# A change to a kernel

A Trainium2 kernel in Tile. Each change is traced through the code before it is run; then its result is given, and at the end why.

## The inputs

From the reference program:

~~~python
D_MODEL = 1024
BATCH = 1
SEQ = 1024
DEPTH = 1
HEAD_DIM = 64
BRANCH_WIDTH = D_MODEL // 2
A_GROUPS = ((128, 1), (512, 4), (2048, 16))
A_HEADS = BRANCH_WIDTH // HEAD_DIM
B_HEADS = BRANCH_WIDTH // HEAD_DIM
B_KV_HEADS = B_HEADS // 4
M_HEADS = 4
M_HEAD_DIM = BRANCH_WIDTH // M_HEADS
N_MEM = 256
GRID_W = 64
ROPE_THETA = 10000.0
Q_BLOCK = 128
NORM_EPS = 1e-6
NEG_INF = -1e30
N_BRANCHES = 3
A_QKV = 3 * len(A_GROUPS) * A_HEADS * HEAD_DIM
B_Q = B_HEADS * HEAD_DIM
B_KV = B_KV_HEADS * HEAD_DIM
M_Q = M_HEADS * M_HEAD_DIM
SPLIT_SIZES = (A_QKV, B_Q, B_KV, B_KV, M_Q, BRANCH_WIDTH, BRANCH_WIDTH, BRANCH_WIDTH, N_BRANCHES * D_MODEL)
IN_WIDTH = A_QKV + B_Q + 2 * B_KV + M_Q + 3 * BRANCH_WIDTH + N_BRANCHES * D_MODEL
kernel_name = 'hybrid_dilated_axial_memory_block'
_drawn_inputs = setup_inputs
def setup_inputs(seed: int = 0) -> dict:
    key = jax.random.key(seed)
    ks = jax.random.split(key, 16)
    nrm = jax.random.normal
    f32 = jnp.float32
    return {
        'x': nrm(ks[0], (BATCH, SEQ, D_MODEL), f32),
        'mem': nrm(ks[1], (BATCH, N_MEM, D_MODEL), f32),
        'g_pre': 1.0 + 0.05 * nrm(ks[2], (DEPTH, D_MODEL), f32),
        'w_in': nrm(ks[3], (DEPTH, D_MODEL, IN_WIDTH), f32) * D_MODEL ** -0.5,
        'b_merge': 0.1 * nrm(ks[4], (DEPTH, N_BRANCHES * D_MODEL), f32),
        'q_norm': 1.0 + 0.05 * nrm(ks[5], (DEPTH, HEAD_DIM), f32),
        'k_norm': 1.0 + 0.05 * nrm(ks[6], (DEPTH, HEAD_DIM), f32),
        'g_mem': 1.0 + 0.05 * nrm(ks[7], (DEPTH, D_MODEL), f32),
        'w_mem_kv': nrm(ks[8], (DEPTH, D_MODEL, 2 * M_Q), f32) * D_MODEL ** -0.5,
        'w_br_a': nrm(ks[9], (DEPTH, BRANCH_WIDTH, D_MODEL), f32) * BRANCH_WIDTH ** -0.5,
        'w_br_b': nrm(ks[10], (DEPTH, BRANCH_WIDTH, D_MODEL), f32) * BRANCH_WIDTH ** -0.5,
        'w_br_m': nrm(ks[11], (DEPTH, BRANCH_WIDTH, D_MODEL), f32) * BRANCH_WIDTH ** -0.5,
        'w_out': nrm(ks[12], (DEPTH, D_MODEL, D_MODEL), f32) * D_MODEL ** -0.5,
        'g_post': 1.0 + 0.05 * nrm(ks[13], (DEPTH, D_MODEL), f32),
    }
def setup_inputs(seed=0):
    import zlib
    import numpy as np
    out = dict(_drawn_inputs(seed))
    spreads = {}
    factors = {'q_norm': 10.486, 'k_norm': 3.782, 'g_mem': 8.0, 'w_br_a': 5.11}
    for name, (base, spread) in spreads.items():
        noise = np.random.default_rng([zlib.crc32(name.encode()), seed]).standard_normal(out[name].shape)
        drawn = base * np.exp(spread * noise) if base else spread * noise
        out[name] = __import__('jax').numpy.asarray(drawn.astype(out[name].dtype))
    for name, factor in factors.items():
        out[name] = (out[name] * factor).astype(out[name].dtype)
    return out
~~~

## The kernel

This version passes the check below. Parts that the changes do not touch are left out, as marked.

~~~python
from contextlib import ExitStack
import numpy as np
import concourse.bass as bass
import concourse.tile as tile
from concourse import mybir
from concourse._compat import with_exitstack
F32 = mybir.dt.float32
R = mybir.dt.float32r
AF = mybir.ActivationFunctionType
OP = mybir.AluOpType
AX = mybir.AxisListType
D = 1024
S = 1024
NT = 8
P = 128
EPS = 1e-6
HD = 64
DIL = (1, 4, 16)
C_ID, C_KM, C_GP, C_GM, C_BM, C_END = 0, 128, 130, 138, 146, 426
B_COS, B_SIN, B_QN, B_QS, B_KN, B_KS = 0, 512, 170, 234, 298, 362
M_SCALE = 128 ** -0.5
def key_blocks(g):
    if g == 2:
        return [(c, 128) for c in range(0, S, 128)]
    L = S // DIL[g]
    out = []
    for c0 in range(0, S, L):
        out.append((c0, 64))
        out += [(c0 + o, 128) for o in range(64, L - 64, 128)]
        out.append((c0 + L - 64, 64))
    return out
def window(g, T):
    if g == 2:
        return T * 128, T * 128 + 128, 256
    L = S // DIL[g]
    c0 = (T * 128) // L * L
    lo = max(T * 128 - 64, c0)
    hi = min(T * 128 + 192, c0 + L)
    return lo, hi, lo - (T * 128 - 64)
@with_exitstack
def block(ctx: ExitStack, tc: tile.TileContext, x, xT, memT, cst, msk, bcst, tabA, gpost,
          wu, wb, wmem, wbr, wout, out):
    nc = tc.nc
    V, A, G, PE = nc.vector, nc.scalar, nc.gpsimd, nc.tensor
    const = ctx.enter_context(tc.tile_pool(name="const", bufs=1))
    hp = ctx.enter_context(tc.tile_pool(name="hp", bufs=16))
    wp = ctx.enter_context(tc.tile_pool(name="wp", bufs=2))
    ps = ctx.enter_context(tc.tile_pool(name="ps", bufs=1, space=bass.MemoryType.PSUM))
    dram = ctx.enter_context(tc.tile_pool(name="dram", bufs=1, space=bass.MemoryType.DRAM))
    def psd():
        return ps.tile([P, 512], F32, name="d", tag="d", bufs=2)
    bank = {}
    def phase_psum(name, s2=0, s1=0, t=0, o=0):
        assert 2 * s2 + s1 + t + o <= 6
        bank["n"] = (s2, s1, t, o)
        bank["pool"] = tc.tile_pool(name=name, bufs=1, space=bass.MemoryType.PSUM, reuse_waits="tile")
        bank["p"] = bank["pool"].__enter__()
    def end_psum():
        bank["pool"].__exit__(None, None, None)
    def pss():
        return bank["p"].tile([P, 2, 512], F32, name="sc", tag="s2", bufs=bank["n"][0])
    def pss1():
        return bank["p"].tile([P, 512], F32, name="s1", tag="s1", bufs=bank["n"][1])
    def pst():
        return bank["p"].tile([P, 4, 128], F32, name="tr", tag="t", bufs=bank["n"][2])
    def pso():
        return bank["p"].tile([P, 512], F32, name="ov", tag="o", bufs=bank["n"][3])
    phase_psum("ps_m", s1=3, t=2, o=1)
    cs = const.tile([P, C_END], F32, name="cs")
    nc.sync.dma_start(cs, cst)
    ident = cs[:, C_ID:C_ID + 128]
    ones = const.tile([P, 1], F32, name="ones")
    V.memset(ones, 1.0)
    mhalf = const.tile([P, 16], F32, name="mhalf")
    V.memset(mhalf, -0.5)
    hbm = const.tile([P, 24], F32, name="hbm")
    V.tensor_scalar(hbm, cs[:, C_BM:C_BM + 24], 0.5, None, op0=OP.mult)
    def split(dst_h, dst_l, src):
        A.activation(dst_h, src, AF.Copy)
        V.tensor_tensor(dst_l, src, dst_h.bitcast(F32), op=OP.subtract)
    def load_w(src, n=1024):
        raw = wp.tile([P, 1024], F32, name="wr", bufs=3)
        nc.sync.dma_start(raw[:, :n], src)
        wh = wp.tile([P, 1024], R, name="wh")
        wl = wp.tile([P, 1024], R, name="wl")
        split(wh[:, :n], wl[:, :n], raw[:, :n])
        k = n // 128
        return (wh[:, :n].rearrange("p (k f) -> p k f", k=k),
                wl[:, :n].rearrange("p (k f) -> p k f", k=k))
    def passes(out_ps, terms):
        n = len(terms)
        for i, (a, b) in enumerate(terms):
            PE.matmul(out_ps, a, b, start=i == 0, stop=i == n - 1)
    def rstd_of(dst, ssq, n, post=None):
        G.tensor_scalar(dst, ssq, 1.0 / n, EPS, op0=OP.mult, op1=OP.add)
        w = dst.shape[-1]
        G.tensor_tensor(dst, dst, mhalf[:, :w], op=OP.pow)
        if post is not None:
            G.tensor_scalar(dst, dst, post, None, op0=OP.mult)
    ctx.enter_context(tc.manual_schedule(engines={mybir.EngineType.PE}))
    hh = [hp.tile([P, S], R, name=f"hh{k}", tag="big") for k in range(8)]
    hl = [hp.tile([P, S], R, name=f"hl{k}", tag="big") for k in range(8)]
    def dense(w, half, dst):
        wh, wl = w
        t = slice(half * 512, half * 512 + 512)
        for k in range(8):
            PE.matmul(dst, wh[:, k, :], hh[k][:, t], start=k == 0, stop=False)
            yield 216
            PE.matmul(dst, wh[:, k, :], hl[k][:, t], start=False, stop=False)
            yield 216
            PE.matmul(dst, wl[:, k, :], hh[k][:, t], start=False, stop=k == 7)
            yield 216
    queue = []
    ready = {}
    def prepare(n):
        if n < len(queue) and n not in ready:
            ready[n] = queue[n][0]()
    done = [0]
    def run_items(count):
        for _ in range(count):
            n = done[0]
            prepare(n)
            prepare(n + 1)
            yield from queue[n][1](ready.pop(n))
            done[0] += 1
    def cost_items(count):
        return sum(q[2] for q in queue[done[0]:done[0] + count])
    def weave(count, att=None, att_cost=0.0, lead=1.0):
        dg = run_items(count)
        dc = cost_items(count)
        d = a = 0.0
        live_d, live_a = True, att is not None
        while live_d or live_a:
            if live_d and (not live_a or a / att_cost >= min(1.0, d / dc * lead)):
                try:
                    d += next(dg)
                except StopIteration:
                    live_d = False
                    d = 1e18
            else:
                try:
                    a += next(att)
                except StopIteration:
                    live_a = False
    UNIT = 48 * 216.0
    def add_unit(src, evac):
        def gen(w):
            for half in range(2):
                p = psd()
                yield from dense(w, half, p)
                evac(half, p)
        queue.append((lambda: load_w(src), gen, UNIT))
    fp = {}
    thd = dram.tile([24, P, S], F32, name="thd")
    spilled = set()
    def add_filler(j):
        spilled.add(j)
        def evac(half, p):
            th = fp["p"].tile([P, 512], F32, name="fth", bufs=2)
            A.activation(th, p, AF.Tanh, scale=0.5, bias=hbm[:, j:j + 1])
            nc.sync.dma_start(thd[j, :, half * 512:half * 512 + 512], th)
        add_unit(wu[U_M + j], evac)
    def add_gate(i, p_):
        def evac(half, p):
            th = fp["p"].tile([P, 512], F32, name="fth", bufs=2)
            A.activation(th, p, AF.Tanh, scale=0.5)
            V.scalar_tensor_tensor(th, th, 1.0, p, op0=OP.add, op1=OP.mult)
            nc.sync.dma_start(g2d[i, p_, :, half * 512:half * 512 + 512], th)
        add_unit(wu[U_G + 4 * i + p_], evac)
    g2d = dram.tile([3, 4, P, S], F32, name="g2d")
    od = dram.tile([3, 4, P, S], F32, name="od")
    std = dram.tile([4, 2, 3, 2, S], F32, name="std")
    wgd = dram.tile([4, 2, 3, S], F32, name="wgd")
    def pool(name, side="left"):
        p = tc.tile_pool(name=name, bufs=1, side=side, reuse_waits="tile")
        return p, p.__enter__()
    def close(p):
        p.__exit__(None, None, None)
    startp, st = pool("start")
    kvp, kvl = pool("kvl", "right")
    mlp, ml = pool("ml", "right")
    mbp, mb = pool("mb", "right")
    KS = kvl.tile([P, 2, S], R, name="KS")
    VS = kvl.tile([P, NT, 2, 128], R, name="VS")
    kmh = ml.tile([P, 4, 256], R, name="kmh")
    kml = ml.tile([P, 4, 256], R, name="kml")
    vmh = ml.tile([P, 2, 4, 128], R, name="vmh")
    vml = ml.tile([P, 2, 4, 128], R, name="vml")
    xk = [[None] * 8, [None] * 8]
    def load_x(e):
        for k in range(8):
            t = st.tile([P, 512], F32, name=f"xk{e}{k}")
            (nc.sync if k % 2 else nc.scalar).dma_start(t, xT[k, :, e * 512:e * 512 + 512])
            xk[e][k] = t
    def cols_of(pool_, acc, n):
        p = pst()
        for T in range(n):
            PE.transpose(p[:, T, :], acc[:, T * 128:T * 128 + 128], ident)
        col = pool_.tile([P, 4], F32, name="col", bufs=2)
        V.tensor_reduce(col[:, :n], p[:, :n], axis=AX.X, op=OP.add)
        rstd_of(col[:, :n], col[:, :n], D)
        return col
    def rows_of(col, n):
        p = pst()
        for T in range(n):
            PE.transpose(p[:, T, :], col[:, T:T + 1].to_broadcast([P, 128]), ident)
        return p[:, :n].rearrange("p a b -> p (a b)")
    accs_x = [st.tile([P, 512], F32, name=f"acc{e}") for e in range(2)]
    def x_sq(e, k):
        if k == 0:
            A.activation(accs_x[e], xk[e][k], AF.Square)
        else:
            sq = st.tile([P, 512], F32, name="sq", bufs=2)
            A.activation(sq, xk[e][k], AF.Square)
            (G if e else V).tensor_tensor(accs_x[e], accs_x[e], sq, op=OP.add)
    def x_halves(e, bc, also=None):
        t = slice(e * 512, e * 512 + 512)
        def scale(k):
            V.scalar_tensor_tensor(xk[e][k], xk[e][k], cs[:, C_GP + k:C_GP + k + 1], bc, op0=OP.mult, op1=OP.mult)
            A.activation(hh[k][:, t], xk[e][k], AF.Copy)
        for k in range(9):
            if k < 8:
                scale(k)
            if k > 0:
                j = k - 1
                (G if e and j % 2 else V).tensor_tensor(hl[j][:, t], xk[e][j], hh[j][:, t].bitcast(F32), op=OP.subtract)
                if also:
                    also(j)
    def fetch_wb(c0):
        raws = []
        for i in range(2):
            raw = wp.tile([P, 1024], F32, name="wr", bufs=3)
            rv = raw.rearrange("p (k f) -> p k f", k=4)
            nc.sync.dma_start(rv, wb[:, 4 * i:4 * i + 4, c0:c0 + 256])
            raws.append(rv)
        return raws
    def load_wb(c0, raws=None):
        raws = raws or fetch_wb(c0)
        th = mb.tile([P, 8, 256], R, name="wbh")
        tl = mb.tile([P, 8, 256], R, name="wbl")
        for i in range(2):
            split(th[:, 4 * i:4 * i + 4], tl[:, 4 * i:4 * i + 4], raws[i])
        return th, tl
    def proj_tok(w, T, dst):
        th, tl = w
        t = slice(T * 128, T * 128 + 128)
        for k in range(8):
            PE.matmul(dst, hh[k][:, t], th[:, k], start=k == 0, stop=False)
            yield 109
            PE.matmul(dst, hl[k][:, t], th[:, k], start=False, stop=False)
            yield 109
            PE.matmul(dst, hh[k][:, t], tl[:, k], start=False, stop=k == 7)
            yield 109
    def qk_norm_rope(p, nh, T, Ct, St, post, dst, E=G, between=None):
        w = nh * 64
        t1 = mb.tile([P, 256], F32, name="t1b", bufs=2)
        t2 = mb.tile([P, 256], F32, name="t2b", bufs=2)
        A.activation(t2[:, :w], p[:, :w], AF.Square)
        ss = mb.tile([P, 4], F32, name="ssb", bufs=2)
        V.tensor_reduce(ss[:, :nh], t2[:, :w].rearrange("p (h d) -> p h d", h=nh), axis=AX.X, op=OP.add)
        rstd_of(ss[:, :nh], ss[:, :nh], HD, post)
        pv = p[:, :w].rearrange("p (h d) -> p h d", h=nh)
        t1v = t1[:, :w].rearrange("p (h d) -> p h d", h=nh)
        t2v = t2[:, :w].rearrange("p (h d) -> p h d", h=nh)
        V.tensor_tensor(t1v, pv, Ct[:, T][:, None, :].to_broadcast([P, nh, 64]), op=OP.mult)
        for j in range(2):
            a, b = slice(32 * j, 32 * j + 32), slice(32 - 32 * j, 64 - 32 * j)
            V.tensor_tensor(t2v[:, :, a], pv[:, :, b], St[:, T, a][:, None, :].to_broadcast([P, nh, 32]), op=OP.mult)
        E.tensor_tensor(t1[:, :w], t1[:, :w], t2[:, :w], op=OP.add)
        if between:
            between()
        E.tensor_tensor(dst, t1v[:, :, None, :].to_broadcast([P, nh, 2, 64]),
                        ss[:, :nh, None, None].to_broadcast([P, nh, 2, 64]), op=OP.mult)
    late = []
    def kv_out(T, kn):
        tp = pst()
        for kv in range(2):
            PE.transpose(tp[:, kv, :], kn[:, kv].rearrange("p a b -> p (a b)"), ident)
        kd = KS[:, :, T * 128:T * 128 + 128]
        A.activation(kd, tp[:, 0:2, :], AF.Copy)
        V.tensor_tensor(kd[64:128], tp[64:128, 0:2, :], kd[64:128].bitcast(F32), op=OP.subtract)
    def b_kv(w):
        kns = []
        for T in range(NT):
            if T == 1:
                col = cols_of(st, accs_x[1], 4)
            if T == 2:
                x_halves(1, rows_of(col, 4))
            p = psd() if T % 2 else pss1()
            yield from proj_tok(w, T, p[:, 0:256])
            kn = mb.tile([P, 2, 2, 64], F32, name="kn", bufs=3)
            def v_out():
                vv = p[:, 128:256].rearrange("p (h d) -> p h d", h=2)
                A.activation(VS[:, T, :, 0:64], vv, AF.Copy)
                V.tensor_tensor(VS[:, T, :, 64:128], vv, VS[:, T, :, 0:64].bitcast(F32), op=OP.subtract)
            qk_norm_rope(p, 2, T, tabs["Ck"], tabs["Sk"], None, kn, V, v_out)
            kns.append(kn)
            if T > 1:
                kv_out(T - 2, kns[T - 2])
                yield 218
        late.append(lambda: kv_out(NT - 1, kns[NT - 1]))
        late.append(lambda: kv_out(NT - 2, kns[NT - 2]))
    def b_q(c, w):
        for T in range(NT):
            p = psd() if T % 2 else pss1()
            yield from proj_tok(w, T, p[:, 0:256])
            qk_norm_rope(p, 4, T, tabs["Cq"], tabs["Sq"], -0.125, QN[T][:, 4 * c:4 * c + 4])
    PROJ = 8 * 24 * 109.0
    load_x(0)
    wb0 = fetch_wb(512)
    bt = st.tile([P, 1024], F32, name="bt")
    nc.sync.dma_start(bt, bcst)
    load_x(1)
    queue.append((lambda: load_wb(512, wb0), b_kv, PROJ))
    add_gate(2, 0)
    ET = mybir.EngineType
    manual = tc.manual_schedule(engines={ET.Activation, ET.DVE, ET.Pool})
    manual.__enter__()
    for k in range(8):
        x_sq(0, k)
    col = cols_of(st, accs_x[0], 4)
    prepare(0)
    tabs = {}
    for nm, (src, gv) in dict(Ck=(B_COS, B_KN), Sk=(B_SIN, B_KS), Cq=(B_COS, B_QN), Sq=(B_SIN, B_QS)).items():
        t = (st if nm[1] == "k" else mb).tile([P, NT, 64], F32, name=nm)
        tabs[nm] = t
    def table(nm, src, gv):
        G.tensor_tensor(tabs[nm], bt[:, src:src + 512].rearrange("p (t d) -> p t d", t=NT),
                        cs[:, gv:gv + 64][:, None, :].to_broadcast([P, NT, 64]), op=OP.mult)
    table("Ck", B_COS, B_KN)
    table("Sk", B_SIN, B_KS)
    x_halves(0, rows_of(col, 4), lambda k: x_sq(1, k))
    table("Cq", B_COS, B_QN)
    table("Sq", B_SIN, B_QS)
    weave(1)
    manual.__exit__(None, None, None)
    close(startp)
    memp, st = pool("mem")
    fp["p"] = st
    mt = st.tile([P, 8, 256], F32, name="mt")
    for c in range(2):
        nc.sync.dma_start(mt[:, 4 * c:4 * c + 4], memT[:, 4 * c:4 * c + 4])
    mh = st.tile([P, 8, 256], R, name="mh")
    mlo = st.tile([P, 8, 256], R, name="mlo")
    for c in range(8):
        gcol = cs[:, C_GM + c:C_GM + c + 1]
        A.activation(mh[:, c], mt[:, c], AF.Copy, scale=gcol)
        V.scalar_tensor_tensor(mlo[:, c], mt[:, c], gcol, mh[:, c].bitcast(F32), op0=OP.mult, op1=OP.subtract)
    mbc = st.tile([P, 256], F32, name="mbc")
    A.activation(mt, mt, AF.Square)
    macc = st.tile([P, 256], F32, name="macc")
    V.tensor_reduce(macc, mt.rearrange("p k t -> p t k"), axis=AX.X, op=OP.add)
    def mem_norm():
        V.tensor_copy(mbc, rows_of(cols_of(st, macc, 2), 2))
    def kv_prep(u):
        raw = wp.tile([P, 1024], F32, name="wr", bufs=3)
        nc.sync.dma_start(raw, wmem[u])
        wh = wp.tile([P, 1024], R, name="wh")
        wl = wp.tile([P, 1024], R, name="wl")
        A.activation(wh, raw, AF.Copy)
        (G if u % 2 else V).tensor_tensor(wl, raw, wh.bitcast(F32), op=OP.subtract)
        return wh.rearrange("p (k f) -> p k f", k=8), wl.rearrange("p (k f) -> p k f", k=8)
    def kv_evac(u, p):
        t = st.tile([P, 256], F32, name="kvt", bufs=2)
        V.scalar_tensor_tensor(t, p[:, 0:256], -M_SCALE if u < 4 else 1.0, mbc, op0=OP.mult, op1=OP.mult)
        if u < 4:
            split(kmh[:, u], kml[:, u], t)
        else:
            def tail():
                tp = pst()
                for j in range(2):
                    PE.transpose(tp[:, j, :], t[:, j * 128:j * 128 + 128], ident)
                split(vmh[:, :, u - 4, :], vml[:, :, u - 4, :], tp[:, 0:2, :])
            late.append(tail)
    def add_kv(u):
        def gen(w):
            wh, wl = w
            p = psd()
            for k in range(8):
                for i, (a, b) in enumerate([(wh[:, k, :], mh[:, k]), (wh[:, k, :], mlo[:, k]), (wl[:, k, :], mh[:, k])]):
                    PE.matmul(p[:, 0:256], a, b, start=k == 0 and i == 0, stop=k == 7 and i == 2)
                    yield 109
                if k == 4 and late:
                    late.pop()()
            if u == 0:
                mem_norm()
            kv_evac(u, p)
        queue.append((lambda: kv_prep(u), gen, 24 * 109.0))
    MQ = {}
    def mq_unit(h):
        def evac(half, p):
            if half == 0:
                MQ[h] = (mt_.tile([P, S], R, name="mqh", bufs=1), mt_.tile([P, S], R, name="mql", bufs=1))
            qh, ql = MQ[h]
            t = slice(half * 512, half * 512 + 512)
            split(qh[:, t], ql[:, t], p)
            if late:
                late.pop()()
        add_unit(wu[U_MQ + h], evac)
    for u in range(8):
        add_kv(u)
# ... lines 402 to 405 left out
    QN = [ql_.tile([P, 8, 2, 64], F32, name=f"qn{T}") for T in range(NT)]
    mtp, mt_ = pool("mt")
    fp["p"] = mt_
    def m_att(h):
        qh, ql = MQ[h]
        for _ in range(4):
            yield 250
        st = {}
        def scores(n):
            sv = pss1().rearrange("p (t k) -> p t k", t=2)
            nm = mt_.tile([P, 2], F32, name="mnm", bufs=3)
            l = mt_.tile([P, 2], F32, name="mls", bufs=3)
            pm = mt_.tile([P, 2, 256], F32, name="pm", bufs=2)
            for j in range(2):
                t = slice((2 * n + j) * 128, (2 * n + j) * 128 + 128)
                passes(sv[:, j], [(qh[:, t], kmh[:, h]), (qh[:, t], kml[:, h]), (ql[:, t], kmh[:, h])])
            V.tensor_reduce(nm, sv, axis=AX.X, op=OP.min)
            for j in range(2):
                A.activation(pm[:, j], sv[:, j], AF.Exp, scale=-1.0, bias=nm[:, j:j + 1], accum_out=l[:, j:j + 1])
            rl = mt_.tile([P, 2], F32, name="mrl", bufs=4)
            V.reciprocal(rl, l)
            for j in range(2):
                V.tensor_scalar(pm[:, j], pm[:, j], rl[:, j:j + 1], None, op0=OP.mult)
            st[n] = pm
        def trans(n):
            pm = st[n]
            tp = pst().rearrange("p (k t) q -> p k t q", k=2)
            for kt in range(2):
                for j in range(2):
                    PE.transpose(tp[:, kt, j, :], pm[:, j, kt * 128:kt * 128 + 128], ident)
            ph = mt_.tile([P, 2, 256], R, name="mph", bufs=1)
            pl = mt_.tile([P, 2, 256], R, name="mpl", bufs=1)
            split(ph, pl, tp.rearrange("p k t q -> p k (t q)"))
            st[n] = (ph, pl)
        def pv(n):
            ph, pl = st.pop(n)
            o = pso()
            terms = []
            for kt in range(2):
                terms += [(vmh[:, kt, h], ph[:, kt]), (vmh[:, kt, h], pl[:, kt]), (vml[:, kt, h], ph[:, kt])]
            passes(o[:, 0:256], terms)
            om = mt_.tile([P, 256], F32, name="om", bufs=2)
            A.activation(om, o[:, 0:256], AF.Copy)
            nc.sync.dma_start(od[2, h, :, n * 256:n * 256 + 256], om)
        for n in range(7):
            if n < 4:
                scores(n)
            yield 654
            if 0 <= n - 2 < 4:
                trans(n - 2)
            yield 436
            if 0 <= n - 3 < 4:
                pv(n - 3)
            yield 654
    M_COST = 1000.0 + 7 * (654 * 2 + 436.0)
    queue.append((lambda: load_wb(0), lambda w: b_q(0, w), PROJ))
    mq_unit(1)
    queue.append((lambda: load_wb(256), lambda w: b_q(1, w), PROJ))
    mq_unit(2)
    mq_unit(3)
    add_gate(2, 1)
    weave(1)
    weave(2, m_att(0), M_COST, 1.2)
    weave(2, m_att(1), M_COST, 1.2)
    weave(1, m_att(2), M_COST, 1.0)
    weave(1, m_att(3), M_COST, 1.0)
    close(mtp)
    close(mbp)
# ... lines 474 to 476 left out
    with tc.tile_pool(name="ba", bufs=1, reuse_waits="tile") as ba:
        fp["p"] = ba
        QQ = {}
        def q_prep(T, c):
            if c == 0:
                QQ[T] = (ba.tile([P, 8, 128], R, name="QH", bufs=2), ba.tile([P, 8, 128], R, name="QL", bufs=2))
            QH, QL = QQ[T]
            tp = pst()
            for j in range(4):
                PE.transpose(tp[:, j, :], QN[T][:, 4 * c + j].rearrange("p a b -> p (a b)"), ident)
            split(QH[:, 4 * c:4 * c + 4], QL[:, 4 * c:4 * c + 4], tp)
        def b_att():
            st = {}
            def scores(i, x):
                T, kv = divmod(i, 2)
                j, c = divmod(x, 2)
                if x == 0:
                    st[i] = dict(P=[], l=ba.tile([P, 2, 4], F32, name="bl", bufs=2))
                d = st[i]
                QH, QL = QQ[T]
                h = kv * 4 + j
                if c == 0:
                    d["nm"] = ba.tile([P, 3], F32, name="bnm", bufs=4)
# ... lines 500 to 503 left out
                passes(s, [(QH[:, h], kc), (QL[:, h], kc)])
                V.tensor_reduce(nm[:, c:c + 1], s, axis=AX.X, op=OP.min)
                d["s"].append(s)
                if c == 1:
                    V.tensor_tensor(nm[:, 2:3], nm[:, 0:1], nm[:, 1:2], op=OP.min)
                    pp = ba.tile([P, S], F32, name="bp", bufs=8)
                    for e in range(2):
                        A.activation(pp[:, e * 512:e * 512 + 512], d["s"][e], AF.Exp, scale=-1.0, bias=nm[:, 2:3],
                                     accum_out=d["l"][:, e, j:j + 1])
                    d["P"].append(pp)
                    rl = ba.tile([P, 1], F32, name="brl", bufs=2)
                    V.tensor_tensor(rl, d["l"][:, 0, j:j + 1], d["l"][:, 1, j:j + 1], op=OP.add)
                    V.reciprocal(rl, rl)
                    (G if j < 2 else V).tensor_scalar(pp, pp, rl, None, op0=OP.mult)
            def trans(i, kt):
                d = st[i]
                tp = pst()
                for j in range(4):
                    PE.transpose(tp[:, j, :], d["P"][j][:, kt * 128:kt * 128 + 128], ident)
                ph = ba.tile([P, 512], R, name="bph", bufs=2)
                pl = ba.tile([P, 512], R, name="bpl", bufs=2)
                split(ph, pl, tp.rearrange("p a b -> p (a b)"))
                d[kt] = (ph, pl)
            def pv(i, kt):
                T, kv = divmod(i, 2)
                d = st[i]
                if kt == 0:
                    d["o"] = pso()
                o = d["o"]
                ph, pl = d[kt]
                PE.matmul(o, VS[:, kt, kv], ph, start=kt == 0, stop=False)
                PE.matmul(o, VS[:, kt, kv], pl, start=False, stop=kt == NT - 1)
                if kt == NT - 1:
                    ob = ba.tile([64, 4, 128], F32, name="obt", bufs=2)
                    obv = ob.rearrange("p a b -> p (a b)")
                    A.activation(obv, o[64:128], AF.Copy)
                    V.tensor_tensor(obv, obv, o[0:64], op=OP.add)
                    st.pop(i)
                    for j in range(4):
                        h = kv * 4 + j
                        nc.sync.dma_start(od[1, h // 2, (h % 2) * 64:(h % 2) * 64 + 64, T * 128:T * 128 + 128], ob[:, j])
            q_prep(0, 0)
            yield 436
            q_prep(0, 1)
            yield 436
            for _ in range(6):
                yield 300
            for n in range(8 * 16 + LAG_P):
                i, x = divmod(n, 8)
                m = n - LAG_T
                if 0 <= m < 128:
                    trans(*divmod(m, 8))
                    yield 436
                if n < 128:
                    scores(i, x)
                    yield 432
                    if i % 2 and i < 15 and x in (3, 5):
                        q_prep((i + 1) // 2, (x - 3) // 2)
                        yield 436
                m = n - LAG_P
                if 0 <= m < 128:
                    pv(*divmod(m, 8))
                    yield 432
        B_COST = 16 * (8 * 1300.0 + 464.0)
        ng = 0
        for i in (2, 1, 0):
            for p_ in range(4):
                if (i, p_) not in ((2, 0), (2, 1)):
                    add_gate(i, p_)
                    ng += 1
        for j in FILL_B:
            add_filler(j)
            ng += 1
        weave(ng, b_att(), B_COST, 1.0)
    close(qp)
    close(kvp)
    end_psum()
    phase_psum("ps_a", s1=2, t=2, o=2)
    cbp, cb = pool("cb", "right")
    with tc.tile_pool(name="aa", bufs=1, reuse_waits="tile") as aa:
        fp["p"] = aa
        mask = aa.tile([P, 384], F32, name="mask")
        nc.sync.dma_start(mask, msk)
        tab = aa.tile([P, 2, S], F32, name="tab")
        nc.sync.dma_start(tab, tabA)
        def class_view(ap, g):
            if g == 0:
                return ap
            return ap.rearrange("p (u r) -> p r u", r=DIL[g])
        def cls(ap, g):
            if g == 0:
                return ap
            return ap.rearrange("p (r u) -> p r u", r=DIL[g])
        OPS = {}
        def rope_half(o, half, p):
            t = slice(half * 512, half * 512 + 512)
            t2 = aa.tile([P, 512], F32, name="t2a", bufs=2)
            V.tensor_tensor(o[:, t], p, tab[:, 0, t], op=OP.mult)
            V.tensor_tensor(t2[0:64], p[64:128], tab[64:128, 1, t], op=OP.mult)
            V.tensor_tensor(t2[64:128], p[0:64], tab[0:64, 1, t], op=OP.mult)
            G.tensor_tensor(o[:, t], o[:, t], t2, op=OP.add)
        def add_a(p_, g):
            base = (p_ * 3 + g) * 3
            d = OPS[p_, g] = {}
            def q_evac(half, p):
                if half == 0:
                    d["rot"] = aa.tile([P, S], F32, name="rot", bufs=1)
                rope_half(d["rot"], half, p)
                if half == 1:
                    d["q"] = (aa.tile([P, S], R, name="aqh", bufs=2), aa.tile([P, S], R, name="aql", bufs=2))
                    split(cls(d["q"][0], g), cls(d["q"][1], g), class_view(d["rot"], g))
            def k_evac(half, p):
                if half == 0:
                    d["rot"] = aa.tile([P, S], F32, name="rot", bufs=1)
                rope_half(d["rot"], half, p)
                if half == 1:
                    kh = aa.tile([P, 2, S], R, name="akh", bufs=1)
                    kl = aa.tile([P, 2, S], R, name="akl", bufs=1)
                    ov = class_view(d["rot"], g)
                    for h in range(2):
                        mc = cs[:, C_KM + h:C_KM + h + 1]
                        A.activation(cls(kh[:, h], g), ov, AF.Copy, scale=mc)
                        V.scalar_tensor_tensor(cls(kl[:, h], g), ov, mc, cls(kh[:, h], g).bitcast(F32),
                                               op0=OP.mult, op1=OP.subtract)
                    d["k"] = (kh, kl)
            def v_evac(half, p):
                if half == 0:
                    d["vt"] = aa.tile([P, S], F32, name="vta", bufs=1)
                vt = d["vt"]
                n = S // DIL[g]
                if g == 0:
                    A.activation(vt[:, half * 512:half * 512 + 512], p, AF.Copy)
                else:
                    r = DIL[g]
                    A.activation(vt.rearrange("p (r u) -> p r u", r=r)[:, :, half * (n // 2):(half + 1) * (n // 2)],
                                 p.rearrange("p (u r) -> p r u", r=r), AF.Copy)
            add_unit(wu[base], q_evac)
            add_unit(wu[base + 1], k_evac)
            add_unit(wu[base + 2], v_evac)
        def a_att(p_, g):
            blocks = key_blocks(g)
            d = OPS.pop((p_, g))
            qh, ql = d["q"]
            kh, kl = d["k"]
            vt = d["vt"]
            for _ in range(4):
                yield 300
            vh = aa.tile([P, 12, 128], R, name="avh", bufs=1)
            vl = aa.tile([P, 12, 128], R, name="avl", bufs=1)
# ... lines 653 to 655 left out
            for lst in (full, part):
                for i0 in range(0, len(lst), 4):
                    grp = lst[i0:i0 + 4]
                    tp = pst()
                    n = blocks[grp[0]][1]
                    for j, b in enumerate(grp):
                        PE.transpose(tp[:n, j, :], vt[:, blocks[b][0]:blocks[b][0] + n], ident)
                    i1 = len(pos)
                    split(vh[:n, i1:i1 + len(grp)], vl[:n, i1:i1 + len(grp)], tp[:n, :len(grp)])
                    for b in grp:
                        pos[b] = len(pos)
                    yield 436
            og = cb.tile([P, S], F32, name="og", bufs=4)
            OG[p_, g] = og
            sts = cb.tile([P, 2, 2, NT], F32, name="sts", bufs=2)
            st = {}
            def scores(T):
# ... lines 673 to 677 left out
                pr = aa.tile([P, 2, 256], F32, name="pra", bufs=4)
                for h in range(2):
                    V.tensor_tensor_reduce(pr[:, h, :n], sv[:, h], mask[:, mo:mo + n], 1.0, 3.0e38, OP.add, OP.min,
                                           sts[:, h, 0, T:T + 1])
                    A.activation(pr[:, h, :n], pr[:, h, :n], AF.Exp, scale=-1.0, bias=sts[:, h, 0, T:T + 1],
# ... lines 683 to 685 left out
            def trans(T):
                lo, hi, mo = window(g, T)
                pr = st[T]
                kb = [(i, c - lo, m) for i, (c, m) in enumerate(blocks) if lo <= c < hi]
                assert sum(m for _, _, m in kb) == hi - lo
                fl = [b for b in kb if b[2] == 128]
                pt = [b for b in kb if b[2] == 64]
                tp = pst().rearrange("p (b h) q -> p b h q", h=2)
                ph = aa.tile([P, 2, 2, 128], R, name="aph", bufs=2)
                pl = aa.tile([P, 2, 2, 128], R, name="apl", bufs=2)
                for b, (i, c, m) in enumerate(fl + pt):
                    for h in range(2):
                        PE.transpose(tp[:m, b, h, :], pr[:, h, c:c + m], ident)
                nf = len(fl)
                split(ph[:, :nf], pl[:, :nf], tp[:, :nf])
                if pt:
                    split(ph[:64, nf:nf + len(pt)], pl[:64, nf:nf + len(pt)], tp[:64, nf:nf + len(pt)])
                st[T] = (ph, pl, fl + pt)
                return 218 * len(kb)
            def pv(T):
                ph, pl, kb = st.pop(T)
                T2, tt = divmod(T, 2)
                if tt == 0:
                    st["o"] = pso().rearrange("p (t h q) -> p t h q", t=2, h=2)
                ovp = st["o"]
                terms = []
                for b, (i, c, m) in enumerate(kb):
                    j = pos[i]
                    terms += [(vh[:m, j], ph[:m, b]), (vh[:m, j], pl[:m, b]), (vl[:m, j], ph[:m, b])]
                passes(ovp[:, tt], terms)
                if tt == 1:
                    for h in range(2):
                        hs = slice(h * 64, h * 64 + 64)
                        src = ovp[hs, :, h, :]
                        if g == 0:
                            dst = og[hs, T2 * 256:T2 * 256 + 256].rearrange("p (t q) -> p t q", t=2)
                        elif g == 1:
                            dst = og[hs].rearrange("p (u r) -> p r u", r=4)[:, T2].rearrange("p (t q) -> p t q", t=2)
                        else:
                            src = src.rearrange("p t (c u) -> p t c u", c=2)
                            dst = og[hs].rearrange("p (u r) -> p r u", r=16)[:, 4 * T2:4 * T2 + 4].rearrange(
                                "p (t c) u -> p t c u", t=2)
                        A.activation(dst, src, AF.Copy)
                return 327 * len(kb)
# ... lines 730 to 739 left out
            sr = cb.tile([32, 128], F32, name="sr", bufs=1)
# ... lines 741 to 760 left out
        OG = {}
        A_COST = (14500.0, 14000.0, 10000.0)
        def combine(p_, ogs):
            cpt = cb.tile([P, 3, 2, 16], F32, name="cpt", bufs=1)
            for h in range(2):
                nc.sync.dma_start(cpt[h * 64:h * 64 + 64], std[p_, h].rearrange("g s (i e) -> i g s e", e=16))
            mn = cb.tile([P, 16], F32, name="cmn", bufs=2)
            V.tensor_tensor(mn, cpt[:, 0, 0], cpt[:, 1, 0], op=OP.min)
            V.tensor_tensor(mn, mn, cpt[:, 2, 0], op=OP.min)
            eg = cb.tile([P, 3, 16], F32, name="ceg", bufs=1)
            V.tensor_tensor(eg, cpt[:, :, 0], mn[:, None, :].to_broadcast([P, 3, 16]), op=OP.subtract)
            A.activation(eg, eg, AF.Exp, scale=-1.0)
            dn = cb.tile([P, 3, 16], F32, name="cdn", bufs=1)
            V.tensor_tensor(dn, eg, cpt[:, :, 1], op=OP.mult)
            ds_ = cb.tile([P, 16], F32, name="cds", bufs=2)
# ... lines 776 to 781 left out
            for g in range(3):
                for e in range(2):
                    wgt = cb.tile([P, 512], F32, name="wgt", bufs=1)
# ... lines 785 to 808 left out
    with tc.tile_pool(name="mg", bufs=1, reuse_waits="tile") as mg:
        accs = [None] * 8
        def mg_unit(i, f):
            th = mg.tile([P, S], F32, name="th", bufs=3)
# ... lines 813 to 823 left out
        def y_unit(n, i, f, th, gh, gl):
# ... lines 825 to 833 left out
            if n == 0:
                accs[f] = mg.tile([P, S], F32, name=f"acc{f}")
# ... lines 836 to 839 left out
        def g_prep(i):
            gh, gl = [], []
            for k in range(4):
                ot = mg.tile([P, S], F32, name="ot", bufs=2)
                nc.sync.dma_start(ot, od[i, k])
                gt = mg.tile([P, S], F32, name="gt", bufs=2)
                nc.sync.dma_start(gt, g2d[i, k])
                V.scalar_tensor_tensor(ot, ot, 0.5, gt, op0=OP.mult, op1=OP.mult)
                a = mg.tile([P, S], R, name=f"gh{k}")
                b = mg.tile([P, S], R, name=f"gl{k}")
# ... lines 850 to 855 left out
        for m in range(len(steps) + 2):
# ... lines 857 to 859 left out
            if m >= 2:
                n, i, f = steps[m - 2]
                if f == 0:
                    if n == 0:
# ... lines 864 to 866 left out
                        fo = ctx.enter_context(tc.tile_pool(name="fo", bufs=1, side="right", reuse_waits="tile"))
# ... lines 868 to 870 left out
        gp = fo.tile([P, D], F32, name="gp")
        nc.sync.dma_start(gp, gpost)
        wo = []
        for k in range(8):
            raw = wp.tile([P, 1024], F32, name="wr", bufs=3)
            nc.sync.dma_start(raw, wout[k])
            a = hp.tile([P, D], R, name=f"woh{k}", tag="big")
            b = hp.tile([P, D], R, name=f"wol{k}", tag="big")
            split(a, b, raw)
            wo.append((a, b))
        for T in range(NT):
            t = slice(T * 128, T * 128 + 128)
            ah = wp.tile([P, 8, 128], R, name="wh")
            al = wp.tile([P, 8, 128], R, name="wl")
            for k in range(8):
                A.activation(ah[:, k], accs[k][:, t], AF.Copy, scale=0.5)
                V.scalar_tensor_tensor(al[:, k], accs[k][:, t], 0.5, ah[:, k].bitcast(F32), op0=OP.mult, op1=OP.subtract)
            s = pss()
            terms = [[], []]
            for k in range(8):
                for half in range(2):
                    c = slice(half * 512, half * 512 + 512)
                    terms[half] += [(ah[:, k], wo[k][0][:, c]), (ah[:, k], wo[k][1][:, c]), (al[:, k], wo[k][0][:, c])]
            order = [(h, j) for j in range(24) for h in range(2)] if T < NT - 1 else [(h, j) for h in range(2) for j in range(24)]
            for h, j in order:
                a, b = terms[h][j]
                PE.matmul(s[:, h], a, b, start=j == 0, stop=j == 23)
            sv = s.rearrange("p a b -> p (a b)")
            xt = fo.tile([P, D], F32, name="xt", bufs=1)
            nc.sync.dma_start(xt, x[t, :])
            res = fo.tile([P, D], F32, name="res", bufs=2)
            ss = fo.tile([P, 2], F32, name="fss", bufs=2)
            if T < NT - 1:
                A.activation(res, sv, AF.Square, accum_out=ss[:, 0:1])
                rstd_of(ss[:, 0:1], ss[:, 0:1], D)
                V.scalar_tensor_tensor(res, sv, ss[:, 0:1], gp, op0=OP.mult, op1=OP.mult)
                G.tensor_tensor(res, res, xt, op=OP.add)
                nc.sync.dma_start(out[t, :], res)
            else:
                for h in range(2):
                    A.activation(res[:, h * 512:h * 512 + 512], s[:, h], AF.Square, accum_out=ss[:, h:h + 1])
                V.tensor_tensor(ss[:, 0:1], ss[:, 0:1], ss[:, 1:2], op=OP.add)
                rstd_of(ss[:, 0:1], ss[:, 0:1], D)
                for h in range(2):
                    c = slice(h * 512, h * 512 + 512)
                    V.scalar_tensor_tensor(res[:, c], s[:, h], ss[:, 0:1], gp[:, c], op0=OP.mult, op1=OP.mult)
                    V.tensor_tensor(res[:, c], res[:, c], xt[:, c], op=OP.add)
                    (nc.sync if h else nc.scalar).dma_start(out[t, c], res[:, c])
    end_psum()
LAG_T, LAG_P = 10, 11
LA_T, LA_P = 2, 3
FILL_B = (7, 6, 5, 4, 15, 14)
FILL_A = (3, 13, 12)
U_G = 36
U_MQ = 48
U_M = 52
def layout(inp):
# ... lines 928 to 932 left out
    r['x'] = c(x)
    r['xT'] = c(x.T.reshape(8, P, S))
    r['memT'] = c(inp['mem'][0].T.reshape(8, P, 256).transpose(1, 0, 2))
    def unit(cols):
        return w[:, cols].reshape(8, P, 128).transpose(1, 0, 2)
    i32 = np.arange(32)
    pair = np.concatenate([i32, 64 + i32, 32 + i32, 96 + i32])
    units = []
    for p in range(4):
        for g in range(3):
            b = (g * 8 + 2 * p) * 64
            units.append(unit(b + pair))
            units.append(unit(1536 + b + pair))
            units.append(unit(3072 + b + np.arange(128)))
    for i in range(3):
        for p in range(4):
            units.append(unit(5888 + 512 * i + 128 * p + np.arange(128)))
    for h in range(4):
        units.append(unit(5376 + 128 * h + np.arange(128)))
    for j in range(24):
        units.append(unit(7424 + 128 * j + np.arange(128)))
    r['wu'] = c(np.stack(units)).reshape(len(units), P, 1024)
    i16 = np.arange(16)
    hp = np.concatenate([i16, 32 + i16, 16 + i16, 48 + i16])
# ... lines 957 to 978 left out
    def angles(pos, dr):
        half = dr // 2
        inv = np.power(f(10000.0), -np.arange(half, dtype=f) * f(2.0) / f(dr))
        a = pos.astype(f)[:, None] * inv[None, :]
        return np.cos(a), np.sin(a)
# ... lines 984 to 1005 left out
_ORDER = ['x', 'xT', 'memT', 'cst', 'msk', 'bcst', 'tabA', 'gpost', 'wu', 'wb', 'wmem', 'wbr', 'wout']
def kernel(**inputs):
# ... lines 1008 to 1013 left out
    for n in _ORDER:
        a = np.ascontiguousarray(arr[n])
        arrays[f"in_{n}"] = a
        args.append(nc.dram_tensor(f"in_{n}", a.shape, mybir.dt.from_np(a.dtype), kind="ExternalInput").ap())
    args.append(nc.dram_tensor("out_0", (S, D), F32, kind="ExternalOutput").ap())
# ... lines 1019 to 1023 left out
~~~

## The check

Each version is built for the chip and then run in the instruction-level simulator with its race detector on. The run must end, and the outputs must be finite and agree with the reference within bounds. A version can fail by a data race, a semaphore race, a deadlock, NaN or inf, wrong values, a read of memory that it has not written, or a refusal by the build. The simulator fills memory that was never written with NaN and refuses most reads of bytes that still belong to an earlier tile. Tile gives a tile its slot at its first write; tiles of one tag take their slots in the order in which the code first writes them, while other ready work may be reordered; a deadlock over slots is found when the kernel is built.

## Change 1, to the kernel above

~~~diff
--- before.py
+++ after.py
@@ -112,7 +112,10 @@
             yield 216
     queue = []
     ready = {}
+    early = {}
     def prepare(n):
+        if n == len(queue) and n in early and n not in ready:
+            ready[n] = early[n]()
         if n < len(queue) and n not in ready:
             ready[n] = queue[n][0]()
     done = [0]
@@ -120,7 +123,8 @@
         for _ in range(count):
             n = done[0]
             prepare(n)
-            prepare(n + 1)
+            if queue[n][1] is not b_kv:
+                prepare(n + 1)
             yield from queue[n][1](ready.pop(n))
             done[0] += 1
     def cost_items(count):
@@ -190,7 +194,7 @@
     def load_x(e):
         for k in range(8):
             t = st.tile([P, 512], F32, name=f"xk{e}{k}")
-            (nc.sync if k % 2 else nc.scalar).dma_start(t, xT[k, :, e * 512:e * 512 + 512])
+            nc.sync.dma_start(t, xT[k, :, e * 512:e * 512 + 512])
             xk[e][k] = t
     def cols_of(pool_, acc, n):
         p = pst()
@@ -282,24 +286,30 @@
     def b_kv(w):
         kns = []
         for T in range(NT):
-            if T == 1:
-                col = cols_of(st, accs_x[1], 4)
-            if T == 2:
+            if T == PREP_T:
+                prepare(done[0] + 1)
+            if T == 5:
+                table("Cq", B_COS, B_QN)
+                table("Sq", B_SIN, B_QS)
+            if T == X_T:
                 x_halves(1, rows_of(col, 4))
             p = psd() if T % 2 else pss1()
             yield from proj_tok(w, T, p[:, 0:256])
-            kn = mb.tile([P, 2, 2, 64], F32, name="kn", bufs=3)
+            if T == 0:
+                col = cols_of(st, accs_x[1], 4)
+            kn = mb.tile([P, 2, 2, 64], F32, name="kn", bufs=4)
             def v_out():
                 vv = p[:, 128:256].rearrange("p (h d) -> p h d", h=2)
                 A.activation(VS[:, T, :, 0:64], vv, AF.Copy)
                 V.tensor_tensor(VS[:, T, :, 64:128], vv, VS[:, T, :, 0:64].bitcast(F32), op=OP.subtract)
             qk_norm_rope(p, 2, T, tabs["Ck"], tabs["Sk"], None, kn, V, v_out)
             kns.append(kn)
-            if T > 1:
-                kv_out(T - 2, kns[T - 2])
+            if T > 2:
+                kv_out(T - 3, kns[T - 3])
                 yield 218
         late.append(lambda: kv_out(NT - 1, kns[NT - 1]))
         late.append(lambda: kv_out(NT - 2, kns[NT - 2]))
+        late.append(lambda: kv_out(NT - 3, kns[NT - 3]))
     def b_q(c, w):
         for T in range(NT):
             p = psd() if T % 2 else pss1()
@@ -330,8 +340,6 @@
     table("Ck", B_COS, B_KN)
     table("Sk", B_SIN, B_KS)
     x_halves(0, rows_of(col, 4), lambda k: x_sq(1, k))
-    table("Cq", B_COS, B_QN)
-    table("Sq", B_SIN, B_QS)
     weave(1)
     manual.__exit__(None, None, None)
     close(startp)
@@ -340,16 +348,17 @@
     mt = st.tile([P, 8, 256], F32, name="mt")
     for c in range(2):
         nc.sync.dma_start(mt[:, 4 * c:4 * c + 4], memT[:, 4 * c:4 * c + 4])
+    mbc = st.tile([P, 256], F32, name="mbc")
+    msq = st.tile([P, 8, 256], F32, name="msq")
+    A.activation(msq, mt, AF.Square)
+    macc = st.tile([P, 256], F32, name="macc")
+    V.tensor_reduce(macc, msq.rearrange("p k t -> p t k"), axis=AX.X, op=OP.add)
     mh = st.tile([P, 8, 256], R, name="mh")
     mlo = st.tile([P, 8, 256], R, name="mlo")
     for c in range(8):
         gcol = cs[:, C_GM + c:C_GM + c + 1]
         A.activation(mh[:, c], mt[:, c], AF.Copy, scale=gcol)
         V.scalar_tensor_tensor(mlo[:, c], mt[:, c], gcol, mh[:, c].bitcast(F32), op0=OP.mult, op1=OP.subtract)
-    mbc = st.tile([P, 256], F32, name="mbc")
-    A.activation(mt, mt, AF.Square)
-    macc = st.tile([P, 256], F32, name="macc")
-    V.tensor_reduce(macc, mt.rearrange("p k t -> p t k"), axis=AX.X, op=OP.add)
     def mem_norm():
         V.tensor_copy(mbc, rows_of(cols_of(st, macc, 2), 2))
     def kv_prep(u):
@@ -358,7 +367,7 @@
         wh = wp.tile([P, 1024], R, name="wh")
         wl = wp.tile([P, 1024], R, name="wl")
         A.activation(wh, raw, AF.Copy)
-        (G if u % 2 else V).tensor_tensor(wl, raw, wh.bitcast(F32), op=OP.subtract)
+        (V if u % 2 else G).tensor_tensor(wl, raw, wh.bitcast(F32), op=OP.subtract)
         return wh.rearrange("p (k f) -> p k f", k=8), wl.rearrange("p (k f) -> p k f", k=8)
     def kv_evac(u, p):
         t = st.tile([P, 256], F32, name="kvt", bufs=2)
@@ -464,6 +473,7 @@
     mq_unit(2)
     mq_unit(3)
     add_gate(2, 1)
+    early[len(queue)] = lambda: load_w(wu[U_G + 10])
     weave(1)
     weave(2, m_att(0), M_COST, 1.2)
     weave(2, m_att(1), M_COST, 1.2)
@@ -514,7 +524,7 @@
                     rl = ba.tile([P, 1], F32, name="brl", bufs=2)
                     V.tensor_tensor(rl, d["l"][:, 0, j:j + 1], d["l"][:, 1, j:j + 1], op=OP.add)
                     V.reciprocal(rl, rl)
-                    (G if j < 2 else V).tensor_scalar(pp, pp, rl, None, op0=OP.mult)
+                    (G if j < (2 if i else 1) else V).tensor_scalar(pp, pp, rl, None, op0=OP.mult)
             def trans(i, kt):
                 d = st[i]
                 tp = pst()
@@ -551,7 +561,9 @@
             for n in range(8 * 16 + LAG_P):
                 i, x = divmod(n, 8)
                 m = n - LAG_T
-                if 0 <= m < 128:
+                if m < 0:
+                    yield START_PAD
+                elif m < 128:
                     trans(*divmod(m, 8))
                     yield 436
                 if n < 128:
@@ -560,11 +572,13 @@
                     if i % 2 and i < 15 and x in (3, 5):
                         q_prep((i + 1) // 2, (x - 3) // 2)
                         yield 436
+                else:
+                    yield END_PAD
                 m = n - LAG_P
                 if 0 <= m < 128:
                     pv(*divmod(m, 8))
                     yield 432
-        B_COST = 16 * (8 * 1300.0 + 464.0)
+        B_COST = 16 * 11000.0 + 10 * START_PAD + 11 * END_PAD
         ng = 0
         for i in (2, 1, 0):
             for p_ in range(4):
@@ -574,6 +588,7 @@
         for j in FILL_B:
             add_filler(j)
             ng += 1
+        early[len(queue)] = lambda: load_w(wu[2])
         weave(ng, b_att(), B_COST, 1.0)
     close(qp)
     close(kvp)
@@ -637,9 +652,9 @@
                     r = DIL[g]
                     A.activation(vt.rearrange("p (r u) -> p r u", r=r)[:, :, half * (n // 2):(half + 1) * (n // 2)],
                                  p.rearrange("p (u r) -> p r u", r=r), AF.Copy)
-            add_unit(wu[base], q_evac)
-            add_unit(wu[base + 1], k_evac)
-            add_unit(wu[base + 2], v_evac)
+            units = [(base, q_evac), (base + 1, k_evac), (base + 2, v_evac)]
+            for u, evac in units if base else units[::-1]:
+                add_unit(wu[u], evac)
         def a_att(p_, g):
             blocks = key_blocks(g)
             d = OPS.pop((p_, g))
@@ -917,6 +932,8 @@
                     V.tensor_tensor(res[:, c], res[:, c], xt[:, c], op=OP.add)
                     (nc.sync if h else nc.scalar).dma_start(out[t, c], res[:, c])
     end_psum()
+START_PAD, END_PAD = 250, 300
+X_T, PREP_T = 1, 3
 LAG_T, LAG_P = 10, 11
 LA_T, LA_P = 2, 3
 FILL_B = (7, 6, 5, 4, 15, 14)
~~~

### Trace

1. Hunks in order.
- `prepare` gains `early`: a load keyed by a queue index not yet filled; tags `wr`, `wh`, `wl`.
- `run_items` skips `prepare(n + 1)` for `b_kv`.
- `load_x`: all DMAs on `nc.sync`.
- `b_kv`: `prepare(done[0] + 1)` at T=3, tables `Cq`, `Sq` at T=5, `cols_of` at T=0, `x_halves(1, ...)` at T=1, `kn` bufs 3 to 4, `kv_out` lag 2 to 3, a third `late` entry.
- The two q `table` calls leave the start block.
- Memory norm: new tile `msq`, placed before `mh`, `mlo`.
- `kv_prep`: V and G swapped.
- `early` entry `wu[U_G + 10]` after `add_gate(2, 1)`.
- `pp` scaling: i=0, j=1 moves from G to V.
- `b_att`: pad yields, new `B_COST`.
- `early` entry `wu[2]` before the B weave.
- `add_a`: order v, k, q when `base` is 0.
- Constants `START_PAD`, `END_PAD`, `X_T`, `PREP_T`.

2. Are the new names bound before use? `b_kv` is defined inside `block` before the first `weave(1)` runs `run_items`. `table` and `tabs` exist before that weave too. `col` in `b_kv` is assigned at T=0 after the projection and read at T=1. `done[0]` is 0 during `b_kv`, so `prepare(1)` loads gate (2,0), as before, only later. The constants are module level.

3. Is `accs_x[1]` complete at T=0? `x_halves(0, ..., lambda k: x_sq(1, k))` calls `also(j)` for j=0..7, all before `weave(1)`. `cols_of` therefore follows every accumulation in trace order. `x_halves(1)` writes `hh`/`hl` columns 512:1024 at T=1; the first read is `proj_tok` at T=4. PE order: projection T=0, transposes of `cols_of`, transposes of `rows_of`, projection T=1. The `tensor_reduce` on V sits before `qk_norm_rope(T=0)` and depends only on earlier-traced work. Tag `t` (2 slots): cols tile, rows tile, then `kv_out(0)` at T=3, whose slot's reader, the reduce, is already traced.

4. `kn` slots, 4 deep. T=3 writes kn3 into the fourth slot, then `kv_out(0)`. T=4 writes kn4 over kn0, whose transposes were traced at T=3. T=7 writes kn7 over kn3, read at T=6; `kv_out(4)` follows. kn5, kn6, kn7 stay live for `late`, and no more `kn` tiles are made. Every slot's reader precedes the next writer, so the fixed engine orders give no cycle.

5. Are all `late` entries popped? The list is [7, 6, 5]. The gate's `evac` pops nothing. `add_kv` pops one at k==4: u=0 pops 5, u=1 pops 6, u=2 pops 7, u=3 finds it empty. u=4 appends a tail, u=5 pops it and appends its own, and so on; u=7's tail is popped in `mq_unit`. At u=0 `kv_out` takes a `t` slot before `mem_norm`, as one did before. All eight column blocks of `KS` are written, and pool `mb` closes only after the M weaves.

6. `Cq`, `Sq` at T=5 read `bt` in pool `start`, which closes after `weave(1)`. Their readers, `b_q`, come later. On G the neighbours are `rstd_of` of T=4 and T=5; the tables wait only on DMAs and their own slot.

7. `prepare(1)` at T=3 takes the third `wr` slot, or one released by `load_wb`'s split, and first slots of `wh`, `wl`. Its split on A and V waits on a sync DMA that waits on nothing later. The moved x DMAs keep Tile's dependencies: the writer queue changes, the tracked read-after-write does not.

8. `msq` is written whole from `mt`, which is now left intact, so `mh`/`mlo` read unsquared data and `macc` reads squares. Space: `msq` is 8×256×4 = 8 KiB per partition. Pool `mem`: mt 8, msq 8, mh 8, mlo 8, mbc 1, macc 1, fth 4, kvt 2, about 40 KiB. It opens after `close(startp)`, whose pool held xk 32, acc 4, sq 4, bt 4, Ck/Sk 4, about 48 KiB, beside the same right-side pools. Extra `kn` slot: 1 KiB in `mb`, live also beside `mt` and the QN pool; lines 402 to 405 are left out, so that total cannot be formed.

9. `kv_prep`: `raw`, `wh`, `wl` are SBUF, legal on G. The `pp` scaling with pointer `rl` on V is the form j≥2 uses; operands are SBUF and start at partition 0.

10. First `early` entry. The key is `len(queue)` after `add_gate(2, 1)`. The weaves consume 1+2+2+1+1 = 7 items; six are appended here, plus one pending from the left-out lines. The last item, gate (2,1), at n = len−1 calls `prepare(n + 1)`, which matches the key. The next appended unit: loop `i in (2, 1, 0)` skips (2,0), (2,1), so the first is (2,2), with `wu[U_G + 4*2 + 2]` = `wu[U_G + 10]`. The index agrees. `prepare(n)` later finds `ready[n]` and skips. Lines 474 to 476 are left out. Before the last item, n+1 is below `len(queue)`, so the early branch cannot fire too soon.

11. Slots for that load: `wh`, `wl` have the pool's 2 slots. The current unit holds one; the other was last read by unit n−1, whose matmuls are already traced. This is the same lookahead depth as inside the queue. `wp` lives for the whole kernel, so closing `mtp`, `mbp` and changing the PSUM phase does not touch it.

12. Second `early` entry. ng = 10 gates + 6 fillers = 16, all consumed; the last calls `prepare(len(queue))` and loads `wu[2]`. With `base` = 0 for (p_=0, g=0), `units[::-1]` puts (2, `v_evac`) first, and `layout` makes unit 2 the v columns `3072 + b`. The match needs `add_a(0, 0)` to be the first append after the B weave; that call is in left-out lines.

13. Order v, k, q for (0,0). `vta` (1 slot) is written first. `rot` (1 slot): `k_evac` writes it and reads it into `kh`, `kl` at half 1; `q_evac` then makes a new tile whose first write follows those reads. `d["q"]`, `d["k"]`, `d["vt"]` must all exist when `a_att(0, 0)` starts; the weave that orders this is left out.

14. `b_att` pads. n=0..9: m<0 yields 250; n=10..137 run `trans(0..127)`; n=138: m=128 runs nothing. n=128..138 yield 300, eleven times; ten start pads; both match `B_COST`. The order of `trans`, `scores`, `pv` is unchanged. Only the interleave with gate units shifts; those use tags `d`, `fth`, `wr`, `wh`, `wl`, and attention uses `s1`, `t`, `o`, so no slot is shared. `weave` drains both generators whatever the costs.

15. Weighing. No printed line shows a fault. The riskiest new access is the early load of `wu[2]` and `wu[U_G + 10]`: a mismatch would give wrong values, and `units if base else units[::-1]` and `wu[U_G + 4 * i + p_]` close it as far as printed. Next is SBUF space from the extra `kn` slot and `msq`, bounded in the `mem` phase by the larger `start` pool. The forecast is a pass.

Verdict before the run: it passes the check (chance of passing: 80 in 100).

### Result

The version was refused by the build.

~~~text
ValueError: Not enough space for pool "mt" with 22.3125 kb per partition, max_allocated=0 in MemoryType.SB. There was 21.90625 kb per partition left
  Pool allocated at kernel.py:180
  line 1037, in kernel: block(tc, *args)
~~~

## Trying a fix

Pool "mt" needs 22.3125 kb: `mqh`, `mql`, `pm` and `fth` take 4 KiB each, `mph`, `mpl` and `om` 2 KiB each, and ten statistic slots of 32 bytes make 0.3125. Only 21.90625 kb was left, a deficit of 0.40625. Step 8 left this total open. Pool `mb` still stands while `mt` is open, and `kn` with `bufs=4` adds 2*2*64*4 bytes, 1 KiB, to it; `msq` likely went with pool `mem`. The repair returns that slot and keeps the lag of 3. With three slots, `kn` of T reuses the slot of T-3; here `kv_out(T - 3, ...)` is traced before its first write. Placed right after `proj_tok`, it keeps TensorE's order and leaves exactly tiles 5, 6 and 7 for `late`. No other pool needs to shrink.

~~~diff
--- before.py
+++ after.py
@@ -298,5 +298,8 @@
             if T == 0:
                 col = cols_of(st, accs_x[1], 4)
-            kn = mb.tile([P, 2, 2, 64], F32, name="kn", bufs=4)
+            if T > 2:
+                kv_out(T - 3, kns[T - 3])
+                yield 218
+            kn = mb.tile([P, 2, 2, 64], F32, name="kn", bufs=3)
             def v_out():
                 vv = p[:, 128:256].rearrange("p (h d) -> p h d", h=2)
@@ -305,7 +308,4 @@
             qk_norm_rope(p, 2, T, tabs["Ck"], tabs["Sk"], None, kn, V, v_out)
             kns.append(kn)
-            if T > 2:
-                kv_out(T - 3, kns[T - 3])
-                yield 218
         late.append(lambda: kv_out(NT - 1, kns[NT - 1]))
         late.append(lambda: kv_out(NT - 2, kns[NT - 2]))
~~~

Removing 1 KiB from `mb` should leave 22.90625 kb for 22.3125. At T=3 the transposes of tile 0 now precede the write of tile 3, and likewise up to T=7, so the three slots form no cycle. ScalarE and VectorE evacuate a `t` slot before normalising T, and wait only on earlier work. The refusal may have hidden a fault in the early loads or the v, k, q order, whose callers are partly left out. Chance of passing: 86 in 100.

The patched version passed the check.

The run confirms that the space fits and the build finds no slot cycle with `kv_out` ahead of `kn`; the patched version was not run on a chip. It cures the fault for the check and keeps the lag of 3. It gives up overlap: tile T's write waits for the transposes of T-3, and their evacuations precede T's normalising. A single `t1b` slot would also free 1 KiB, untested. The change's other hunks were not tested alone.

## Why change 1 failed

A pool must fit beside every pool still live at its opening; the build's message sets this rule. The Trainium skill page "SBUF — State Buffer" gives about 208 KiB usable per partition. Before the change three `kn` slots left a margin of 608 B, and that alone protected `mt`; one slot more costs 1024 B and leaves it 416 B short.

On a chip. The build refuses this version, so no program exists and nothing reaches a chip.

The trace in hindsight. Step 8 went wrong. It found the growth, "Extra `kn` slot: 1 KiB in `mb`, live also beside `mt` and the QN pool", then dropped it with "lines 402 to 405 are left out, so that total cannot be formed". The left-out lines hide only the exact total; a lower bound can be formed from the printed tiles.

The pools are `const` 1.875, `hp` 64, `wp` 28, `kvl` 16, `ml` 16, `mb` 28.0625, `QN` 32 and `mt` 22.3125 KiB. They add up to 208.25 KiB with four `kn` slots, against about 208 KiB usable, and to 207.25 KiB with three, as in the patched version. Any further live tile could only raise the total.

The step added up the `mem` and `start` phases instead, and neither was the one refused. Step 15 repeated the error with "bounded in the `mem` phase by the larger `start` pool", which says nothing about the phase in which `mt` opens. It then ranked space below the `early` loads. Its opening, "No printed line shows a fault", is false too, since the tiles in the printed lines already add up to more than the usable SBUF.

To carry over. When a change enlarges a pool, by more `bufs`, a new tile or a larger one, add up in bytes every pool live at that pool's opening and at each later opening while it is live, the pool being opened included, and compare with the usable SBUF. The printed tiles give a lower bound even when some lines are left out.
